# A change to a kernel

A Trainium2 kernel in Tile. Each change is traced through the code before it is run; then its result is given, and at the end why.

## The inputs

From the reference program:

~~~python
D_MODEL = 2048
BATCH = 1
SEQ = 256
DEPTH = 2
CHUNK = 64
Q_BLOCK = 128
N_MIXERS = 2
CONV_WIDTH = 31
N_HEADS = 16
QK_NOPE_DIM = 128
QK_ROPE_DIM = 64
V_HEAD_DIM = 128
Q_LORA_RANK = 512
KV_LORA_RANK = 512
D_FF = 4 * D_MODEL
ROPE_THETA = 10000.0
NORM_EPS = 1e-6
LN_EPS = 1e-5
N_CONV_LAYERS = (DEPTH + 1) // 2
N_MLA_LAYERS = DEPTH // 2
kernel_name = "hybrid_conformer_conv_mla_sqrelu_trunk"
_drawn_inputs = setup_inputs
def setup_inputs(seed: int = 0) -> dict:
    key = jax.random.key(seed)
    ks = iter(jax.random.split(key, 32))
    f32 = jnp.float32
    def dense(shape, fan_in):
        return jax.random.normal(next(ks), shape, f32) * (fan_in ** -0.5)
    def gain(shape):
        return 1.0 + 0.02 * jax.random.normal(next(ks), shape, f32)
    def bias(shape):
        return 0.02 * jax.random.normal(next(ks), shape, f32)
    Nc, Nm, D = N_CONV_LAYERS, N_MLA_LAYERS, D_MODEL
    x = jax.random.normal(next(ks), (BATCH, SEQ, D), f32)
    positions = jnp.broadcast_to(jnp.arange(SEQ, dtype=jnp.int32)[None, :], (BATCH, SEQ))
    return {
        "x": x,
        "positions": positions,
        "norm_mixer_g": gain((DEPTH, D)),
        "norm_mlp_g": gain((DEPTH, D)),
        "conv_w_pw1": dense((Nc, D, 2 * D), D),
        "conv_b_pw1": bias((Nc, 2 * D)),
        "conv_w_dw": dense((Nc, CONV_WIDTH, D), CONV_WIDTH),
        "conv_b_dw": bias((Nc, D)),
        "conv_ln_g": gain((Nc, D)),
        "conv_ln_b": bias((Nc, D)),
        "conv_w_pw2": dense((Nc, D, D), D),
        "conv_b_pw2": bias((Nc, D)),
        "mla_w_in": dense((Nm, D, Q_LORA_RANK + KV_LORA_RANK + QK_ROPE_DIM), D),
        "mla_q_norm_g": gain((Nm, Q_LORA_RANK)),
        "mla_kv_norm_g": gain((Nm, KV_LORA_RANK)),
        "mla_w_q_up": dense((Nm, Q_LORA_RANK, N_HEADS * (QK_NOPE_DIM + QK_ROPE_DIM)), Q_LORA_RANK),
        "mla_w_kv_up": dense((Nm, KV_LORA_RANK, N_HEADS * (QK_NOPE_DIM + V_HEAD_DIM)), KV_LORA_RANK),
        "mla_w_o": dense((Nm, N_HEADS * V_HEAD_DIM, D), N_HEADS * V_HEAD_DIM),
        "mlp_w1": dense((DEPTH, D, D_FF), D),
        "mlp_w2": dense((DEPTH, D_FF, D), D_FF),
        "final_norm_g": gain((D,)),
    }
def setup_inputs(seed=0):
    import zlib
    import numpy as np
    out = dict(_drawn_inputs(seed))
    spreads = {}
    factors = {'norm_mixer_g': 4.019,
     'conv_b_pw1': 4.105,
     'conv_ln_g': 3.94,
     'conv_ln_b': 4.626,
     'conv_b_pw2': 2.671,
     'mla_q_norm_g': 8.0,
     'mla_kv_norm_g': 8.0,
     'final_norm_g': 2.905}
    for name, (base, spread) in spreads.items():
        noise = np.random.default_rng([zlib.crc32(name.encode()), seed]).standard_normal(out[name].shape)
        drawn = base * np.exp(spread * noise) if base else spread * noise
        out[name] = __import__('jax').numpy.asarray(drawn.astype(out[name].dtype))
    for name, factor in factors.items():
        out[name] = (out[name] * factor).astype(out[name].dtype)
    return out
~~~

## The kernel

This version passes the check below. Parts that the changes do not touch are left out, as marked.

~~~python
import math
from contextlib import ExitStack
from fractions import Fraction
import concourse.bass as bass
import concourse.tile as tile
from concourse import mybir
from concourse._compat import with_exitstack
from concourse.masks import make_identity
F32 = mybir.dt.float32
F32R = mybir.dt.float32r
BF16 = mybir.dt.bfloat16
I32 = mybir.dt.int32
AF = mybir.ActivationFunctionType
ALU = mybir.AluOpType
AX = mybir.AxisListType
P = 128
D = 2048
KC = D // P
T = 2
S = T * P
FF = 4 * D
NB = 512
NNB = D // NB
W = 31
PAD = W - 1
H = 16
DN = 128
DR = 64
DV = 128
QR = 512
KR = 512
CHUNK = 64
PARTS = 4
PAD_CONST = 24
PAD_SMALL = 32
PAD_RIGHT = 48
PAD_KV = 8
PAD_O = 56
WB = 6
LOOK = WB // 2 - 1
LAST_PE = 22
SIDE = 2
LAST_SIDE = (3, 6, 4)
JOIN = 14
LEAD = 7
LOOK_UP = 5
REST = (16, 18, 22)
LAST_REST = (20, 17, 0)
FILL_AT = (5, 15)
MIX_ONE, MIX_FIRST, MIX_SECOND = (0, 2, 2, 1, 1, 2, 2, 2), (0, 2, 2, 1, 1, 2, 1, 1, 2), (2, 2, 1, 1, 2, 1, 1, 2)
N_S, N_G = 8, 4
SEVENS = tuple(((2, 3, 4, 5, 6, 7),) * 3 + (last,) for last in ((0, 2, 4), (0, 2)))
MADE = tuple(((0, 2, 1, 3, 4, 5, 6, 7),) * 3 + (last,) for last in ((0, 1, 2, 3, 5, 4, 6, 7), range(8)))
LATE_G = ((5, 6, 7), (4, 5, 6, 7))
N_WARM = 14
N_WARM_LN = (8, 26, 14)
EPS = 1e-6
LN_EPS = 1e-5
SCALE = (DN + DR) ** -0.5
NEG = -1.0e30
TWO_PI = 2.0 * math.pi
def two_pi_parts(n, bits=6):
    rest = Fraction("6.283185307179586476925286766559005768394338798750")
    parts, lsb = [], Fraction(1, 8)
    for _ in range(n):
        q = (rest // lsb) * lsb
        parts.append(float(q))
        rest -= q
        lsb /= 1 << bits
    return parts
PI_PARTS = two_pi_parts(9)
# ... lines 72 to 98 left out
):
    nc = tc.nc
    PSUM = bass.MemoryType.PSUM
    const = ctx.enter_context(tc.tile_pool(name="const", bufs=1))
    main = ctx.enter_context(tc.tile_pool(name="main", bufs=1))
    wpool = ctx.enter_context(tc.tile_pool(name="wpool", bufs=2))
    small = ctx.enter_context(tc.tile_pool(name="small", bufs=2))
    psum, psum_cx = {}, [ExitStack()]
    def repool(name, **banks):
        psum_cx[0].close()
        psum_cx[0] = ExitStack()
        psum.clear()
        for kind, n in banks.items():
            psum[kind] = psum_cx[0].enter_context(tc.tile_pool(name=kind + name, bufs=n, space=PSUM, reuse_waits="tile"))
    ctx.callback(lambda: psum_cx[0].close())
    const.tile([P, PAD_CONST], F32, name="pad_const")
    small.tile([P, PAD_SMALL], F32, tag="pad_small", name="pad_small", bufs=1)
    edge = ctx.enter_context(tc.tile_pool(name="edge", bufs=1, side="right"))
    pad_right = edge.tile([P, PAD_RIGHT], F32, name="pad_right")
    nc.gpsimd.memset(pad_right, 0.0)
    uid = [0]
    def nm(s):
        uid[0] += 1
        return f"{s}_{uid[0]}"
    def acc_tile():
        return psum["acc"].tile([P, NB], F32, tag="acc", name=nm("acc"))
    def tr_tile():
        return psum["tr"].tile([P, NB], F32, tag="tr", name=nm("tr")) if "tr" in psum else acc_tile()
    def load(srcs, nj, pool=None):
        shape = [P, nj, sum(src.shape[-1] for src in srcs)]
        if pool is None:
            raw = wpool.tile(shape, F32, tag="raw", name=nm("raw"), bufs=3)
        else:
            raw = pool.tile(shape, F32, tag="more", name=nm("raw"), bufs=1)
        at = 0
        for src in srcs:
            nc.sync.dma_start(raw[:, :, at : at + src.shape[-1]], src)
            at += src.shape[-1]
        return raw
    def split_half(raw, h, eng):
        _, nj, cols = raw.shape
        js = slice(h * nj // 2, (h + 1) * nj // 2)
        hi = wpool.tile([P, nj // 2, cols], F32R, tag="hi", name=nm("hi"), bufs=WB)
        lo = wpool.tile([P, nj // 2, cols], F32R, tag="lo", name=nm("lo"), bufs=WB)
        nc.scalar.activation(hi, raw[:, js, :], AF.Copy)
        eng.tensor_tensor(lo, raw[:, js, :], hi.bitcast(F32), op=ALU.subtract)
        return hi, lo
    def split(raw, eng):
        half = raw.shape[1] // 2
        parts = [split_half(raw, h, eng) for h in range(2)]
        def at_j(j):
            hi, lo = parts[j // half]
            return hi[:, j % half, :], lo[:, j % half, :]
        return at_j
    def load_split(srcs, nj):
        return split(load(srcs, nj), nc.vector)
    def rows(w, k0, nk, c0, n):
        return w[k0 * P : (k0 + nk) * P, c0 : c0 + n].rearrange(
            "(j p) n -> p j n", p=P
        )
    def mm3(ps, sh, sl, mh, ml, start, stop):
        nc.tensor.matmul(ps, sh, mh, start=start, stop=False)
        nc.tensor.matmul(ps, sl, mh, start=False, stop=False)
        nc.tensor.matmul(ps, sh, ml, start=False, stop=stop)
    def hi_part(ps, hi, scale=1.0):
        nc.scalar.activation(hi, ps, AF.Copy, scale=scale)
    def lo_part(ps, hi, lo, scale=None):
        if scale is None:
            nc.vector.tensor_tensor(lo, ps, hi.bitcast(F32), op=ALU.subtract)
        else:
            nc.vector.scalar_tensor_tensor(
                out=lo, in0=ps, scalar=scale, in1=hi.bitcast(F32), op0=ALU.mult, op1=ALU.subtract
            )
    def rsqrt(ms, n, eps, name):
        v = small.tile([P, n], F32, tag=f"v{name}", name=nm("v"))
        y = small.tile([P, n], F32, tag=f"y{name}", name=nm("y"))
        t = small.tile([P, n], F32, tag=f"t{name}", name=nm("t"))
        nc.vector.tensor_scalar(v, ms, scalar1=eps, scalar2=None, op0=ALU.add)
        nc.scalar.activation(t, v, AF.Sqrt)
        nc.vector.reciprocal(y, t)
        nc.vector.scalar_tensor_tensor(out=t, in0=y, scalar=-0.5, in1=y, op0=ALU.mult, op1=ALU.mult)
        nc.vector.tensor_tensor(t, t, v, op=ALU.mult)
        nc.vector.scalar_tensor_tensor(out=y, in0=t, scalar=1.5, in1=y, op0=ALU.add, op1=ALU.mult)
        return y
    def warm(fn):
        w = small.tile([P, 1], F32, tag="warm", name=nm("warm"))
        nc.scalar.activation(w, ident[:, 0:1], fn)
    def keep_warm(src, n):
        pt = acc_tile()
        for i in range(n):
            nc.tensor.transpose(pt[:, i % 4 * P : (i % 4 + 1) * P], src, ident)
    def rms_rstd(ssq, n_parts, dim, name):
        ms = small.tile([P, T], F32, tag=f"ms{name}", name=nm("ms"))
        if n_parts > 1:
            nc.vector.tensor_reduce(ms, ssq, axis=AX.X, op=ALU.add)
            nc.vector.tensor_scalar(ms, ms, scalar1=1.0 / dim, scalar2=None, op0=ALU.mult)
        else:
            nc.vector.tensor_scalar(ms, ssq[:, :, 0], scalar1=1.0 / dim, scalar2=None, op0=ALU.mult)
        return rsqrt(ms, T, EPS, name)
# ... lines 198 to 212 left out
    xs = main.tile([P, T, D], F32, name="xs")
# ... lines 214 to 221 left out
    ident = const.tile([P, P], F32, name="ident")
    make_identity(nc, ident)
    def stage_rows(pool, srcs, queue):
        stage = pool.tile([P, P], F32, tag="stage", name=nm("stage"), bufs=6)
        at = 0
        for v, r in srcs:
            queue.dma_start(stage[at : at + r, :], v.rearrange("a (c p) -> (a c) p", p=P))
            at += r
        return stage
    def turn(dst, stage):
        n = dst.shape[-1]
        pt = tr_tile()
        nc.tensor.transpose(pt[:, :n], stage[:n, :], ident[:n, :n])
        nc.vector.tensor_copy(dst, pt[:, :n])
    n_vecs, n_vecs2 = (sum(r for _, r in v) for v in (vec_rows, vec_rows2))
    vecs = const.tile([P, n_vecs], F32, name="vecs")
    vecs2 = const.tile([P, n_vecs2], F32, name="vecs2")
# ... lines 239 to 243 left out
    def right_pool(name, bufs):
        xt_cx[0].close()
        xt_cx[0] = ExitStack()
        return xt_cx[0].enter_context(tc.tile_pool(name=name, bufs=bufs, side="right", reuse_waits="tile"))
    ctx.callback(lambda: xt_cx[0].close())
    def open_xt(name):
        pool = right_pool(name, 1)
        xt[:] = [
            pool.tile([P, KC // NNB, 2 * S], F32R, name=nm("xt")) for _ in range(NNB)
        ]
    xhl = lambda k: xt[k // 4][:, k % 4, :]
    xh = lambda k: xhl(k)[:, :S]
    xl = lambda k: xhl(k)[:, S:]
    open_xt("xt0")
    scratch = main.tile([P, NB], F32, name="scratch")
    xh_kt = lambda k, t: xh(k)[:, t * P : (t + 1) * P]
    xl_kt = lambda k, t: xl(k)[:, t * P : (t + 1) * P]
    def residual_stage(last, gain, r_scale=None):
        ssq = small.tile([P, T, NNB], F32, tag="ssq", name=nm("ssq")) if last else None
        def add(n, ps, t):
            sl = slice(n * NB, (n + 1) * NB)
            if r_scale is None:
                nc.vector.tensor_tensor(xs[:, t, sl], ps[t], xs[:, t, sl], op=ALU.add)
            else:
                nc.vector.scalar_tensor_tensor(
                    out=xs[:, t, sl], in0=ps[t], scalar=r_scale[:, t : t + 1], in1=xs[:, t, sl],
                    op0=ALU.mult, op1=ALU.add,
                )
        def prepare(n, only=None):
            sl = slice(n * NB, (n + 1) * NB)
            if last:
                if gain is not None:
                    for j in range(2):
                        to_T(xs, 4 * n + 2 * j, xh, xl, gain)
                for t in range(T) if only is None else [only]:
                    nc.scalar.activation(scratch, xs[:, t, sl], AF.Square, accum_out=ssq[:, t, n : n + 1])
        return ssq, add, prepare
    def product_A(w, k_lo, nk, hi, lo, add, prepare, blocks=range(NNB), due=(), finish=None, before=None):
# ... lines 282 to 286 left out
            def products(u, t):
                for j in range(4):
                    k = 4 * u + j
                    mm3(ps[t], hi(k, t), lo(k, t), *wjs[u](j), k == 0, k == nk - 1)
# ... lines 291 to 314 left out
    NPAIR = FF // P // PARTS // 2
    A11, A22, A12, S3, S1, S2, S4 = range(7)
    class Unit:
        def __init__(self, src, nj, chunks):
            self.src, self.nj, self.chunks = src, nj, chunks
    class Chunk:
        def __init__(self, prep, run, after=(), now=None):
            self.prep, self.run, self.after, self.now, self.tight = prep, run, after, now, False
    def hi_lo(n):
        return [wpool.tile([P, n, NB], F32R, tag=c, name=nm(c), bufs=WB) for c in ("hi", "lo")]
    def split_into(parts, src):
        nc.scalar.activation(parts[0], src, AF.Copy)
        nc.vector.tensor_tensor(parts[1], src, parts[0].bitcast(F32), op=ALU.subtract)
    def stream(chunks, todo, pool):
        units = list(dict.fromkeys(unit for unit, _ in chunks))
        raws, parts, late, homes = {}, {}, [], {}
        def start(home):
            if len(raws) < len(units):
                unit = units[len(raws)]
                homes[unit] = home
                raws[unit] = load([unit.src], unit.nj, home)
        done = [0]
        def prep():
            n = done[0]
            if n == len(chunks):
                return
            done[0] += 1
            unit, c = chunks[n]
            held = late[:]
            late.clear()
            more = unit.chunks[c].prep(raws[unit], parts.setdefault(unit, {}))
            if more is not None:
                late.append(more)
            for fn in held:
                fn()
            if c == unit.last_read:
                start(homes[unit])
        for home in (None, None, None, pool):
            start(home)
        for n, (unit, c) in enumerate(chunks):
            chunk = unit.chunks[c]
            while done[0] < min(n + (LOOK_UP if chunk.tight else WB), len(chunks)):
                if todo:
                    todo.pop(0)()
                prep()
            if done[0] == len(chunks):
                while late:
                    late.pop(0)()
                for fn in todo[: 2 if n < len(chunks) - 1 else None]:
                    todo.remove(fn)
                    fn()
            chunk.run(parts[unit])
            if chunk.now is not None:
                chunk.now()
            todo += chunk.after
        while todo:
            todo.pop(0)()
    def mlp(layer, ssq, next_gain, finish=None, before=None, last_w1=None):
        w1, w2 = mlp_w1[layer], mlp_w2[layer]
        r2 = small.tile([P, T], F32, tag="r2", name=nm("r2"))
        made_stage, pre, first_tiles = [], [], {}
        def u_tile():
            return first_tiles.pop("u", None) or mp.tile([P, 2, 2 * S], F32, tag="U", name=nm("U"), bufs=2)
        def f_tile():
            return first_tiles.pop("f", None) or mp.tile([P, 8, P], F32, tag="W", name=nm("W"), bufs=1)
        def up_units(hs, q, p, extra):
            sevens = SEVENS[layer][q]
            held = {}
            def up_unit(b):
                ps = []
                def chunk(h):
                    def prep(raw, parts):
                        parts[h] = [a.rearrange("p a (j n) -> p (a j) n", n=P) for a in hi_lo(2)]
                        split_into(parts[h], raw[:, 8 * h : 8 * h + 8, :])
                    def run(parts):
                        if not ps:
                            ps.append(acc_tile())
                        wh, wl = parts.pop(h)
                        for j in range(8):
                            k = 8 * h + j
                            nc.tensor.matmul(ps[0], wh[:, j, :], xhl(k), start=k == 0, stop=False)
                            nc.tensor.matmul(ps[0][:, :S], wl[:, j, :], xh(k), start=False, stop=k == KC - 1)
                    def out():
                        if b == 0:
                            held["u"] = u_tile()
                        nc.scalar.activation(held["u"][:, b, :], ps[0], AF.Copy)
                    if h == 0:
                        return Chunk(prep, run)
                    return Chunk(prep, run, [add, square, forms, part] + extra if b == 1 else [], now=out)
                unit = Unit(rows(w1, 0, KC, ((q * NPAIR + p) * 2 + b) * P, P), KC, [chunk(h) for h in range(2)])
                unit.last_read = 1
                return unit
            def add():
                v = held["u"][:, :, :S]
                nc.vector.tensor_tensor(v, v, held["u"][:, :, S:], op=ALU.add)
            def square():
                v = held["u"][:, :, :S]
                nc.scalar.activation(v, v, AF.Relu)
                if p in sevens:
                    held["f"] = f = f_tile()
                    nc.scalar.activation(f[:, 0:4, :].rearrange("p (b t) n -> p b (t n)", b=2), v, AF.Square)
                    held["src"], shape, tag, n = f[:, 1:8, :], [P, 7, P], "s", N_S
                else:
                    nc.scalar.activation(v, v, AF.Square)
                    held["src"], shape = v, [P, 2, S]
                    tag, n = ("s", N_S) if q == PARTS - 1 and p in LATE_G[layer] else ("g", N_G)
                held["hl"] = [mp.tile(shape, F32R, tag=tag + c, name=nm(tag + c), bufs=n) for c in "hl"]
            def forms():
                if p in sevens:
                    f = held["f"]
                    nc.vector.tensor_tensor(
                        f[:, 4:6, :], f[:, 0:1, :].broadcast_to([P, 2, P]), f[:, 1:3, :], op=ALU.subtract
                    )
                    nc.vector.tensor_tensor(f[:, 6, :], f[:, 1, :], f[:, 5, :], op=ALU.subtract)
                    nc.vector.tensor_tensor(f[:, 7, :], f[:, 3, :], f[:, 6, :], op=ALU.subtract)
            def part():
                hs[p] = held["hl"]
                split_into(hs[p], held["src"])
            return [up_unit(b) for b in range(2)]
        def down_units(hs, q, n2, held, final):
# ... lines 435 to 446 left out
            def xs_add(n, src, t):
                sl = slice(n * NB, (n + 1) * NB)
                nc.vector.scalar_tensor_tensor(
                    out=xs[:, t, sl], in0=src, scalar=r2[:, t : t + 1], in1=xs[:, t, sl], op0=ALU.mult, op1=ALU.add
                )
            def mm(name, sh, sl, mh, ml, stop):
                if name not in banks:
                    banks[name] = acc_tile()
                mm3(banks[name], sh, sl, mh, ml, name not in seen, stop)
                seen.add(name)
            def plain(p, k, part, n, t):
                gh, gl = (a[:, k, t * P : (t + 1) * P] for a in hs[p])
                bs = n - na
                mm(outs[t, n], gh, gl, part[0][:, bs, :], part[1][:, bs, :], (final or (t, n) == (0, na)) and p == last_plain and k == 1)
            def early():
                while todo:
                    todo.pop(0)()
                s1, s5 = (a[:, i, :] for a in [u_tile()] for i in range(2))
                uv = mp.tile([P, 2, NB], F32, tag="W", name=nm("W"), bufs=1)
                u, v = uv[:, 0, :], uv[:, 1, :]
                def first():
                    nc.scalar.activation(s1, banks["P1"], AF.Copy)
                    nc.scalar.activation(s5, banks["Q5"], AF.Copy)
                    nc.vector.tensor_tensor(u, s1, banks["Q6"], op=ALU.subtract)
                    nc.vector.tensor_tensor(v, u, banks["Q7"], op=ALU.subtract)
                def second():
                    xs_add(nb, s1, 1)
                    xs_add(nb, v, 0)
                def third():
                    nc.vector.tensor_tensor(u, s5, u, op=ALU.subtract)
                    nc.vector.tensor_tensor(v, s5, v, op=ALU.subtract)
                def fourth():
                    xs_add(na, u, 1)
                    xs_add(na, v, 0)
                return [first, second, third, fourth]
            def end():
                if not final:
                    xs_add(na, banks.pop("Q0"), 0)
                    seen.remove("Q0")
                    return
                for t, n in ((0, nb), (1, nb), (1, na), (0, na)):
                    xs_add(n, banks[outs[t, n]], t)
                if last:
                    pre.extend((prepare, n) for n in (na, nb))
            def finale():
                before(nssq)
                for t in range(T):
                    for n in (nb, na):
                        for p, parts in kept:
                            for k in range(2):
                                plain(p, k, parts[k], n, t)
                        xs_add(n, banks[outs[t, n]], t)
                        prepare(n, t)
                    finish(nssq, t)
            def next_prepare():
                if pre:
                    fn, n = pre.pop(0)
                    fn(n)
            def plain_unit(p):
                def chunk(k):
                    def prep(raw, parts):
                        parts[k] = hi_lo(2)
                        split_into(parts[k], raw[:, k, :].rearrange("p (b n) -> p b n", b=2))
                    def run(parts):
                        if tail and p >= NPAIR - 3:
                            if k == 0:
                                kept.append((p, parts))
                            if p == last_plain and k == 1:
                                finale()
                            return
                        for t in range(T):
                            for n in (na, nb):
                                plain(p, k, parts[k], n, t)
                    after = []
                    if p == NPAIR - 2 and last and n2 == NNB // 2 - 1:
                        after = [next_prepare]
                    if k == 1 and p == last_plain and not tail:
                        return Chunk(prep, run, now=end)
                    return Chunk(prep, run, after)
                return [chunk(k) for k in range(2)], 1
            def seven_unit(p):
                x, tt = [], []
                gh_gl = lambda f: (a[:, f, :] for a in hs[p])
                def run(names):
                    def fn(parts):
                        for name, f, key, i in names:
                            part = parts[key]
                            mm(name, *gh_gl(f), part[0][:, i, :], part[1][:, i, :],
                               final and p == last_seven and name in ("P1", "Q5", "Q6", "Q7"))
                    return fn
                def one(raw, parts):
                    x.append(raw.rearrange("p j (b n) -> p (j b) n", b=2))
                    tt.append(mp.tile([P, 2, NB], F32, tag="T", name=nm("T"), bufs=1))
                    parts["one"] = hi_lo(1)
                    nc.vector.tensor_tensor(
                        tt[0], x[0][:, 0:1, :].broadcast_to([P, 2, NB]), x[0][:, 1:3, :], op=ALU.add
                    )
                    split_into(parts["one"], x[0][:, 1:2, :])
                def two(raw, parts):
                    parts["two"] = hi_lo(2)
                    split_into(parts["two"], x[0][:, 2:4, :])
                def t13(raw, parts):
                    parts["t13"] = hi_lo(2)
                    split_into(parts["t13"], tt[0])
                    for i in range(2):
                        nc.vector.tensor_tensor(tt[0][:, i, :], tt[0][:, 0, :], x[0][:, 2 + i, :], op=ALU.add)
                def t24(raw, parts):
                    parts["t24"] = hi_lo(2)
                    return lambda: split_into(parts["t24"], tt[0])
                return [
                    Chunk(one, run([("P1", A11, "one", 0)])),
                    Chunk(two, run([("Q3", S4, "two", 0), ("P2", A12, "two", 1)])),
                    Chunk(t13, run([("Q5", S1, "t13", 0), ("Q7", S3, "t13", 1)])),
                    Chunk(
                        t24, run([("Q6", S2, "t24", 0), ("P4", A22, "t24", 1)]),
                        now=todo_early if final and p == last_seven else None,
                    ),
                ], 2
            def todo_early():
                first, *others = early()
                first()
                todo[:0] = others
            made = []
            for p in range(NPAIR):
                chunks, last_read = seven_unit(p) if p in sevens else plain_unit(p)
                unit = Unit(rows(w2, 2 * (q * NPAIR + p), 2, na * NB, 2 * NB), 2, chunks)
                unit.last_read = last_read
                made.append(unit)
            return made
        with ExitStack() as cx:
            mp = cx.enter_context(tc.tile_pool(name=f"mp{layer}", bufs=1, reuse_waits="tile"))
            todo, chunks = [], []
            def norm():
                r = rms_rstd(ssq, NNB, D, "n")
                nc.vector.tensor_tensor(r2, r, r, op=ALU.mult)
            def put(unit, cs=None):
                chunks.extend((unit, c) for c in (range(len(unit.chunks)) if cs is None else cs))
            def ups(hs, q):
                end = norm if q == 0 else last_w1 if q == PARTS - 1 else None
                return [
                    unit for p in MADE[layer][q]
                    for unit in up_units(hs, q, p, [end] if p == MADE[layer][q][-1] and end is not None else [])
                ]
            hs, run, begun = {}, ({}, set()), False
            for unit in ups(hs, 0):
                put(unit)
            for q in range(PARTS):
                now, hs = hs, {}
                more = ups(hs, q + 1) if q < PARTS - 1 else []
                for n2 in ((0, 1) if q % 2 else (1, 0)):
                    final = q == PARTS - 1 or n2 == 1 - q % 2
                    units = down_units(now, q, n2, run, final)
                    order = SEVENS[layer][q]
                    plain = [p for p in range(NPAIR) if p not in order]
# ... lines 601 to 618 left out
                    if final:
                        run = ({}, set())
            with tc.manual_schedule():
                first_tiles.update(u=u_tile(), f=f_tile())
                stream(chunks, todo, mp)
            return made_stage[0][0], [lambda fn=fn, n=n: fn(n) for fn, n in pre]
    with ExitStack() as cx:
        cv = cx.enter_context(tc.tile_pool(name="cv", bufs=1, reuse_waits="tile"))
        cv2 = cx.enter_context(tc.tile_pool(name="cv2", bufs=2, reuse_waits="tile"))
# ... lines 628 to 631 left out
        NW = W * KC // 4
        w_dw = cv.tile([P, W * KC], F32, name="w_dw")
        vecs_rows = stage_rows(cv, vec_rows, nc.scalar)
        xn = cv.tile([P, T, D], F32, tag="tok", name="xn")
        b2 = cv.tile([P, D], F32, name="b2")
        cn = cv.tile([P, T, D], F32, tag="tok", name="cn")
        sh = cv.tile([P, KC, S], F32R, name="sh")
        sl_ = cv.tile([P, KC, S], F32R, name="sl_")
        stats = cv.tile([P, T, KC // 2, 6], F32, name="stats")
        UC = 2
        NU = UC * KC
        raws, wjs = {}, {}
        def conv_load(n):
            if n < NU:
                c, k = n // UC, n % UC * 8
                raws[n] = load(
                    [rows(conv_w_pw1[0], k, 8, c * P, P), rows(conv_w_pw1[0], k, 8, D + c * P, P)], 8
                )
            elif n < NU + KC // 2:
                raws[n] = load([rows(conv_w_pw2[0], 2 * (n - NU), 2, 0, 2 * NB)], 2)
        def conv_half(n, h):
            if n < NU + KC // 2:
                wjs[n, h] = split_half(raws[n], h, nc.gpsimd if 0 < n + h and (n, h) < (NU + 1, 1) else nc.vector)
        def conv_split(n):
            conv_half(n, 0)
            conv_half(n, 1)
        def conv_w(n, j):
            half = raws[n].shape[1] // 2
            hi, lo = wjs[n, j // half]
            return hi[:, j % half, :], lo[:, j % half, :]
        def conv_mm(c, k0, nk=4):
            for k in range(k0, k0 + nk):
                wh, wl = conv_w(UC * c + k // 8, k % 8)
                for b in range(2):
                    bs = slice(b * P, (b + 1) * P)
                    o = pss[c][b][:, :S]
                    nc.tensor.matmul(o, wh[:, bs], xh(k), start=k == 0, stop=False)
                    nc.tensor.matmul(o, wh[:, bs], xl(k), start=False, stop=False)
                    nc.tensor.matmul(o, wl[:, bs], xh(k), start=False, stop=k == KC - 1)
        pss, ubs, pcs, cas, cts, sides, left = {}, {}, {}, {}, {}, {}, {}
        rest = lambda c: LAST_REST[c - KC + 3] if c > KC - 4 else REST[min(c, 2)]
        n_side = lambda c: LAST_SIDE[c - KC + 3] if c > KC - 4 else SIDE
        tap = lambda c, w: w_dw[:, w * KC + c : w * KC + c + 1]
        def sum_tile():
            return psum["sum"].tile([P, NB], F32, tag="sum", name=nm("sum"))
        def ca_part(c):
            if c // 2 not in cas:
                cas[c // 2] = cv2.tile([P, 2 * S], F32, tag="ca", name=nm("ca"))
            return cas[c // 2][:, c % 2 * S : (c % 2 + 1) * S]
        def glu(c):
            ub = ubs[c] = cv2.tile([P, PAD + S], F32, tag="ub", name=nm("ub"), bufs=3)
            (nc.vector if c == KC - 1 else nc.gpsimd).memset(ub[:, 0:PAD], 0.0)
            sg = cv2.tile([P, S], F32, tag="sg", name=nm("sg"), bufs=1)
# ... lines 685 to 690 left out
            else:
                vb = cv2.tile([P, S], F32, tag="vb", name=nm("vb"), bufs=1)
                nc.scalar.activation(vb, va[:, :S], AF.Identity, bias=b_pw1[:, c : c + 1])
                nc.gpsimd.tensor_tensor(ub[:, PAD:], vb, sg, op=ALU.mult)
        def product(c, w):
            pr = cv2.tile([P, S], F32, tag="tp", name=nm("tp"), bufs=sum(LAST_SIDE))
            nc.scalar.activation(pr, ubs[c][:, w : w + S], AF.Copy, scale=tap(c, w))
            return pr
        def diag(c, w):
            dg = cv2.tile([P, P], F32, tag="dg", name=nm("dg"), bufs=LAST_PE)
            nc.scalar.activation(dg, ident, AF.Copy, scale=tap(c, w))
            return dg
        dgs, last_sum, turns = [], [], {}
        def last_products(w0, w1):
            for w in range(w0, w1):
                nc.tensor.matmul(
                    last_sum[0], dgs[w], ubs[KC - 1][:, w : w + S], start=w == 0, stop=w == LAST_PE - 1
                )
        def start_sum(c):
# ... lines 710 to 724 left out
            left[c] = list(range(w + n, W))
            left[c].insert(min(JOIN, len(left[c]) - 1), None)
        def side_sum(c):
            ps = sides[c]
            step = 1
            while step < len(ps):
                for i in range(0, len(ps) - step, 2 * step):
                    nc.gpsimd.tensor_tensor(ps[i], ps[i], ps[i + step], op=ALU.add)
                step *= 2
        def dve_tap(c):
# ... lines 735 to 745 left out
            if not left[c]:
                if c == KC - 1:
                    half = cv2.tile([P, S], F32, tag="half", name=nm("half"), bufs=1)
# ... lines 749 to 757 left out
        def dve_taps(c, fill):
            n, last = 0, turns.get("last")
            lead = 0 if c in (0, KC - 1) else LEAD
            while sum(len(v) for v in left.values()) > rest(c):
                ready = [k for k in sorted(left) if left[k] and (k < c or n >= lead)]
                if not ready:
                    break
                if ready[-1] == KC - 1 and len(left[KC - 1]) == 1 and len(ready) > 1:
                    ready.pop()
                k = next((k for k in ready[:2] if k != last), None)
# ... lines 768 to 779 left out
        def to_tokens(c):
            if c % 2 == 0:
                cts[c // 2] = acc_tile() if c == KC - 2 else tr_tile()
            ct = cts[c // 2]
            for t in range(T):
                q = 2 * t + c % 2
                nc.tensor.transpose(
                    ct[:, q * P : (q + 1) * P], ca_part(c)[:, t * P : (t + 1) * P], ident
                )
        def ln_stats(c):
            fill = []
            if c % 2 == 1:
                ct = cts[c // 2]
                for t in range(T):
                    fill.append(
                        lambda t=t: nc.vector.bn_stats(stats[:, t, c // 2, :], ct[:, t * S : (t + 1) * S])
                    )
                fill.append(lambda: nc.scalar.activation(
                    cn[:, :, (c - 1) * P : (c + 1) * P], ct.rearrange("p (t n) -> p t n", t=T), AF.Copy
                ))
            return fill
# ... lines 801 to 803 left out
        for i in range(4):
            w_rows.append(cv.tile([P, P], F32, tag="stage", name=nm("stage"), bufs=6))
# ... lines 806 to 810 left out
        with tc.manual_schedule():
            warm(AF.Sqrt)
            xst = cv.tile([P, NNB, 6], F32, name="xst")
            xsq = cv.tile([P, 2], F32, name="xsq")
            xmv = cv.tile([P, 2], F32, name="xmv")
            ms0 = cv.tile([P, T], F32, name="ms0")
# ... lines 817 to 830 left out
            def norm0(n):
                for t in range(T):
                    nc.vector.tensor_scalar(
                        xn[:, t, n * NB : (n + 1) * NB], xs[:, t, n * NB : (n + 1) * NB],
                        scalar1=r0[:, t : t + 1], scalar2=None, op0=ALU.mult,
                    )
            def turn0(n):
                for j in range(2):
                    pt = acc_tile() if n == 2 else sum_tile() if n == 1 or j == 1 else None
                    to_T(xn, 4 * n + 2 * j, xh, xl, g_mix[0], pt)
# ... lines 841 to 863 left out
            for c in range(1, KC + 1):
# ... lines 865 to 867 left out
                fill = ln_stats(c - 4 if c < KC else KC - 3) if c > 3 else []
                fill, copies = fill[:T], fill[T:]
                if c < KC:
                    pss[c] = [acc_tile() for _ in range(2)]
# ... lines 872 to 882 left out
                else:
# ... lines 884 to 887 left out
                    conv_load(n + 4)
                for f in copies:
                    f()
                if c < KC:
                    conv_mm(c, 8)
                    if c > KC - 4:
                        dgs.extend(diag(KC - 1, w) for w in range(len(dgs), min(len(dgs) + 8, LAST_PE)))
                    if c > 2:
                        to_tokens(c - 3)
# ... lines 897 to 904 left out
            mv = small.tile([P, T, 2], F32, tag="mv", name=nm("mv"))
# ... lines 906 to 911 left out
            def ln_norm(jj):
                ks = slice(2 * jj * P, (2 * jj + 2) * P)
                for t in range(T):
                    nc.vector.tensor_scalar(
                        cn[:, t, ks], cn[:, t, ks], scalar1=mv[:, t, 0:1], scalar2=rl[:, t : t + 1],
                        op0=ALU.subtract, op1=ALU.mult,
                    )
            def ln_swish(jj):
# ... lines 920 to 935 left out
                nc.vector.tensor_tensor(sl_[:, ks, :], sp, sh[:, ks, :].bitcast(F32), op=ALU.subtract)
            sh_kt = lambda k, t: sh[:, k, t * P : (t + 1) * P]
            sl_kt = lambda k, t: sl_[:, k, t * P : (t + 1) * P]
            NP = KC // 2
            for jj in range(3):
# ... lines 941 to 963 left out
        ssq, add, prepare = residual_stage(True, g_mlp[0])
# ... lines 965 to 968 left out
    HR = DR // 2
    with tc.tile_pool(name="rt", bufs=1, reuse_waits="tile") as rt:
        pos_i = rt.tile([P, T], I32, name="pos_i")
        nc.scalar.dma_start(pos_i, positions[0].rearrange("(t p) -> p t", p=P))
        pos = rt.tile([P, T], F32, name="pos")
        nc.vector.tensor_copy(pos, pos_i)
        fr = rt.tile([P, HR], F32, name="fr")
        nc.scalar.dma_start(fr, inv_freq[0:1, :].partition_broadcast(P))
        an = rt.tile([P, T, HR], F32, name="an")
        for t in range(T):
            nc.vector.tensor_scalar(an[:, t, :], fr, scalar1=pos[:, t : t + 1], scalar2=None, op0=ALU.mult)
        MAGIC = 1.5 * 2.0**23
        BIG = 2048.0
        k1 = rt.tile([P, T, HR], F32, name="k1")
        k2 = rt.tile([P, T, HR], F32, name="k2")
        an2 = rt.tile([P, T, HR], F32, name="an2")
        def turns(dst, src, unit):
            nc.vector.tensor_scalar(
                dst, src, scalar1=1.0 / (TWO_PI * unit), scalar2=MAGIC, op0=ALU.mult, op1=ALU.add
            )
            nc.vector.tensor_scalar(dst, dst, scalar1=MAGIC, scalar2=unit, op0=ALU.subtract, op1=ALU.mult)
        def off(dst, src, k, i):
            nc.vector.scalar_tensor_tensor(
                out=dst, in0=k, scalar=-PI_PARTS[i], in1=src, op0=ALU.mult, op1=ALU.add
            )
# ... lines 994 to 1010 left out
        nc.vector.tensor_scalar(
            an, an, scalar1=3.1415925, scalar2=-3.1415925, op0=ALU.min, op1=ALU.max
        )
        sin = const.tile([P, T, HR], F32, name="sin")
        cos = const.tile([P, T, HR], F32, name="cos")
# ... lines 1016 to 1020 left out
    with ExitStack() as cx:
        at = cx.enter_context(tc.tile_pool(name="at", bufs=1, reuse_waits="tile"))
        at2 = cx.enter_context(tc.tile_pool(name="at2", bufs=2, reuse_waits="tile"))
        def rope(dst, src, t, nh, eng):
            a, b = src[:, :, 0:HR], src[:, :, HR:DR]
            cb = cos[:, t : t + 1, :].broadcast_to([P, nh, HR])
            sb = sin[:, t : t + 1, :].broadcast_to([P, nh, HR])
            m = [at2.tile([P, 4, HR], F32, tag=f"m{i}", name=nm("m"), bufs=1)[:, :nh, :] for i in range(4)]
            eng.tensor_tensor(m[0], a, cb, op=ALU.mult)
            eng.tensor_tensor(m[1], b, sb, op=ALU.mult)
            eng.tensor_tensor(m[2], b, cb, op=ALU.mult)
            eng.tensor_tensor(m[3], a, sb, op=ALU.mult)
            eng.tensor_tensor(dst[:, :, 0:HR], m[0], m[1], op=ALU.subtract)
            eng.tensor_tensor(dst[:, :, HR:DR], m[2], m[3], op=ALU.add)
        HG = 4
        NG = H // HG
        DQ = DN + DR
        NKV = (KR + DR) // 2
        NJ = 4
        wq4 = mla_w_q_up[0].rearrange("(j p) (h n) -> p j h n", p=P, n=DQ)
        units, pieces = [], {}
        def unit(key, srcs, shape):
            pieces[key] = len(units)
            units.append((srcs, shape))
        for u in range(KC // 2):
# ... lines 1046 to 1048 left out
        def kv_unit(g, i):
            unit(("kvu", g, i), [rows(mla_w_kv_up[0], 0, NJ, (g * HG + 2 * i) * (DN + DV), 2 * (DN + DV))],
                 [P, NJ, 2 * (DN + DV)])
        def q_units(g):
            hs = slice(g * HG, (g + 1) * HG)
            qn = ("qn", g), [wq4[:, j : j + 1, hs, :DN] for j in range(NJ)], [P, NJ, HG * DN]
            qp = ("qp", g), [wq4[:, j : j + 1, hs, DN:] for j in range(NJ)], [P, NJ, HG * DR]
            for u in (qn, qp) if g == 1 else (qp, qn):
                unit(*u)
# ... lines 1058 to 1069 left out
        def u_load(n):
            if n < len(units):
                srcs, shape = units[n]
                raw = raws[n] = wpool.tile(shape, F32, tag="raw", name=nm("raw"), bufs=3)
                for i, src in enumerate(srcs):
                    dst = raw if len(srcs) == 1 else raw[:, i : i + 1, :]
                    if len(src.shape) == 4:
                        dst = dst.rearrange("p j (h n) -> p j h n", h=src.shape[2])
                    nc.sync.dma_start(dst, src)
        def u_split(n, h):
            if n < len(units):
                parts[n, h] = split_half(raws[n], h, nc.vector)
        def w_at(key, j):
            n = pieces[key]
            half = units[n][1][1] // 2
            hi, lo = parts[n, j // half]
            return hi[:, j % half, :], lo[:, j % half, :]
        def start_unit(key, h):
            n = pieces[key]
            pending.append((n + LOOK, h))
        pending = []
        def prefetch(n=9):
            while pending and n > 0:
                n -= 1
                u, h = pending.pop(0)
                u_split(u, h)
                if h == 1:
                    u_load(u + 3)
        pad_kv = at.tile([P, PAD_KV], F32, name="pad_kv")
        nc.gpsimd.memset(pad_kv, 0.0)
        kvh = at.tile([P, KR // P, S], F32R, name="kvh")
        kvl = at.tile([P, KR // P, S], F32R, name="kvl")
        qh = at.tile([P, QR // P, S], F32R, name="qh")
        ql = at.tile([P, QR // P, S], F32R, name="ql")
        kpA = at.tile([P, S], F32R, name="kpA")
        kpB = at.tile([P, S], F32R, name="kpB")
        qpB = [at.tile([P, HG, S], F32R, name=f"qpB{i}") for i in range(2)]
# ... lines 1107 to 1117 left out
        pad_o = at.tile([P, PAD_O], F32, name="pad_o")
        nc.gpsimd.memset(pad_o, 0.0)
        oh = at.tile([P, H, S], F32R, name="oh")
        ol = at.tile([P, H, S], F32R, name="ol")
        kvh_k, kvl_k, qh_k, ql_k = (lambda k, a=a: a[:, k, :] for a in (kvh, kvl, qh, ql))
        def squares(src, dim):
            sq = small.tile([P, T, 1], F32, tag="sq", name=nm("sq"))
            for t in range(T):
                nc.scalar.activation(scratch, src[:, t, :dim], AF.Square, accum_out=sq[:, t, :])
            return sq
        def normed(src, dim, sq):
            rr = rms_rstd(sq, 1, dim, "m")
            for t in range(T):
                nc.vector.tensor_scalar(
                    src[:, t, :dim], src[:, t, :dim], scalar1=rr[:, t : t + 1], scalar2=None, op0=ALU.mult
                )
        gp = []
        kTs, vvs, qTs, qps, qpAs = {}, {}, {}, {}, {}
        def parts_tile(tag):
            return [gp[0].tile([P, HG, S], F32R, tag=tag + c, name=nm(tag + c)) for c in "hl"]
        def in_parts(o, parts, i):
            hi_part(o, parts[0][:, i, :])
            lo_part(o, parts[0][:, i, :], parts[1][:, i, :])
        def kv_piece(g, i, c):
            key = ("kvu", g, i)
            if i == 0 and c == 0:
                kTs[g] = parts_tile("kT")
                vvs[g] = gp[0].tile([P, T, HG * DV], F32, tag="vv", name=nm("vv"))
# ... lines 1146 to 1179 left out
        def qp_piece(g, t):
# ... lines 1181 to 1189 left out
            qp = at2.tile([P, HG, DR], F32, tag="qp", name=nm("qp"))
            rope(qp, qr, t, HG, nc.gpsimd)
            hl = qps[g, t] = at2.tile([P, HG, 2, DR], F32R, tag="qhl", name=nm("qhl"))
            later.append([4 if g == 0 else 3, lambda: qp_parts(qp, hl)])
        later = []
        def piece(work):
            due = list(later)
            work()
            for e in due:
                e[0] -= 1
                if e[0] == 0:
                    later.remove(e)
                    e[1]()
        def qp_parts(qp, hl):
            hi_part(qp, hl[:, :, 0, :])
            nc.gpsimd.tensor_tensor(hl[:, :, 1, :], qp, hl[:, :, 0, :].bitcast(F32), op=ALU.subtract)
        def qp_turn(g, m):
# ... lines 1207 to 1214 left out
            if m == 0:
                qpAs[g] = gp[0].tile([P, HG, S], F32R, tag="qpA", name=nm("qpA"))
# ... lines 1217 to 1220 left out
        def kv_work(g):
            return [lambda i=i, c=c: kv_piece(g, i, c) for i in range(HG // 2) for c in range(4)]
        def q_work(g):
            qn = [lambda i=i: qn_piece(g, i) for i in range(HG)]
            qp = [lambda t=t: qp_piece(g, t) for t in range(T)]
            return qn + qp if g == 1 else qp + qn
        def group_work(g):
            kv = kv_work(g)
            return q_work(g) + kv
        sides = [(0, 0, P), (1, P, S)]
        scs, prs, zss, pTs = {}, {}, {}, {}
        def scores(h):
            g, i = divmod(h, HG)
            ss = scs[h] = acc_tile()
            mx = at2.tile([P, T], F32, tag="mx", name=nm("mx"))
            zs = zss[h] = at2.tile([P, T], F32, tag="zs", name=nm("zs"))
            pr = prs[h] = at2.tile([P, 3 * P], F32, tag="pr", name=nm("pr"))
# ... lines 1238 to 1252 left out
        def weights(h):
            pr, zs = prs[h], zss.pop(h)
            nc.vector.reciprocal(zs, zs)
            for t, at_, n in sides:
                q = pr[:, at_ : at_ + n]
                nc.vector.tensor_scalar(q, q, scalar1=zs[:, t : t + 1], scalar2=None, op0=ALU.mult)
        def weights_turn(h):
            pr = prs.pop(h)
            pt = tr_tile()
            for b in range(3):
                nc.tensor.transpose(pt[:, b * P : (b + 1) * P], pr[:, b * P : (b + 1) * P], ident)
            pT = pTs[h] = gp[0].tile([P, 3 * P], F32, tag="pT", name=nm("pT"))
            nc.scalar.activation(pT, pt[:, : 3 * P], AF.Copy)
        def values(h):
            g, i = divmod(h, HG)
            pT = pTs.pop(h)
            vs = slice(i * DV, (i + 1) * DV)
            o = acc_tile()[:, :S]
            nc.tensor.matmul(o, vvs[g][:, 0, vs], pT[:, :S], start=True, stop=False)
            nc.tensor.matmul(o[:, P:], vvs[g][:, 1, vs], pT[:, S:], start=False, stop=True)
            hi_part(o, oh[:, h, :])
            lo_part(o, oh[:, h, :], ol[:, h, :])
        oh_kt = lambda k, t: oh[:, k, t * P : (t + 1) * P]
        ol_kt = lambda k, t: ol[:, k, t * P : (t + 1) * P]
        ps_o = []
        def o_piece(k):
            m, j = divmod(k, 2)
            if k == 0:
                ps_o.extend([[acc_tile() for _ in range(T)] for _ in range(2)])
            start_unit(("o", m), j)
            wh, wl = w_at(("o", m), j)
            for b in range(2):
                bs = slice(b * NB, (b + 1) * NB)
                for t in range(T):
                    mm3(ps_o[b][t], oh_kt(k, t), ol_kt(k, t), wh[:, bs], wl[:, bs], k == 0, k == H - 1)
        with tc.manual_schedule():
# ... lines 1289 to 1294 left out
            ckv = at.tile([P, T, KR + DR], F32, tag="cx", name="ckv")
# ... lines 1296 to 1315 left out
            for k in range(KC):
# ... lines 1317 to 1325 left out
                if k == 3:
                    normed(ckv, KR, sq)
                    kps = []
                    for t in range(T):
                        kp = at2.tile([P, 1, DR], F32, tag="kp", name=nm("kp"), bufs=1)
                        rope(kp, ckv[:, t : t + 1, KR:], t, 1, nc.vector)
                        hhl = at2.tile([P, 3, DR], F32R, tag="hhl", name=nm("hhl"))
# ... lines 1333 to 1347 left out
            cq = at.tile([P, T, QR], F32, tag="cx", name="cq")
# ... lines 1349 to 1376 left out
            for g in range(NG):
                for i in range(HG):
                    h = g * HG + i
                    n = -(-len(work) // (HG - i))
                    todo, work = work[:n], work[n:]
                    scores(h)
                    piece(todo.pop(0))
                    prefetch(1)
                    piece(todo.pop(0))
                    if h > 0:
                        weights_turn(h - 1)
# ... lines 1388 to 1392 left out
                    prefetch(1)
                    for w in todo:
                        piece(w)
                        prefetch(1)
                if g + 2 < NG:
                    work = group_work(g + 2)
                elif g + 2 == NG:
                    work = [lambda k=k: o_piece(k) for k in range(H - HG)]
            weights_turn(H - 1)
            values(H - 2)
# ... lines 1403 to 1409 left out
        ssq, add, prepare = residual_stage(True, g_mlp[1])
# ... lines 1411 to 1415 left out
    def load_gain():
        fp = right_pool("fin", 1)
        fin["g"] = gf = fp.tile([P, D], F32, name="gf")
        nc.scalar.dma_start(gf, final_norm_g.rearrange("(a n) -> a n", a=1).partition_broadcast(P))
    def gained(t, n):
        sl = slice(n * NB, (n + 1) * NB)
        nc.vector.tensor_tensor(xs[:, t, sl], xs[:, t, sl], fin["g"][:, sl], op=ALU.mult)
    def finish(ssq, t):
        v = small.tile([P, 1], F32, tag="msf", name=nm("ms"))
        w = small.tile([P, 1], F32, tag="wsf", name=nm("ws"))
        y = small.tile([P, 1], F32, tag="ysf", name=nm("ys"))
        q = small.tile([P, 1], F32, tag="qsf", name=nm("qs"))
        n = NNB - 1
        nc.vector.scalar_tensor_tensor(
            out=part[t], in0=ssq[:, t, n : n + 1], scalar=1.0 / D, in1=part[t], op0=ALU.mult, op1=ALU.add
        )
        n = NNB - 2
        nc.vector.tensor_scalar(v, ssq[:, t, n : n + 1], scalar1=1.0 / D, scalar2=part[t], op0=ALU.mult, op1=ALU.add)
        nc.scalar.activation(w, v, AF.Sqrt)
        nc.vector.reciprocal(y, w)
# ... lines 1436 to 1438 left out
        for n in range(NNB):
# ... lines 1440 to 1446 left out
            nc.sync.dma_start(out[0, t * P : (t + 1) * P, n * NB : (n + 1) * NB], ob)
    part = []
    def before(ssq):
        for t in range(T):
            m = small.tile([P, 1], F32, tag="msp", name=nm("msp"))
            nc.vector.tensor_reduce(m, ssq[:, t, : NNB // 2], axis=AX.X, op=ALU.add)
            nc.vector.tensor_scalar(m, m, scalar1=1.0 / D, scalar2=EPS, op0=ALU.mult, op1=ALU.add)
            part.append(m)
            for n in range(NNB // 2):
                gained(t, n)
    mlp(1, ssq, None, finish, before, load_gain)
_INS = [
# ... lines 1459 to 1462 left out
def kernel(**inputs):
# ... lines 1464 to 1470 left out
    for name, a in given.items():
        arrays[f"in_{name}"] = a
        args.append(nc.dram_tensor(f"in_{name}", a.shape, mybir.dt.from_np(a.dtype), kind="ExternalInput").ap())
    args.append(nc.dram_tensor("out_0", (1, S, D), F32, kind="ExternalOutput").ap())
# ... lines 1475 to 1479 left out
~~~

## The check

Each version is built for the chip and then run in the instruction-level simulator with its race detector on. The run must end, and the outputs must be finite and agree with the reference within bounds. A version can fail by a data race, a semaphore race, a deadlock, NaN or inf, wrong values, a read of memory that it has not written, or a refusal by the build. The simulator fills memory that was never written with NaN and refuses most reads of bytes that still belong to an earlier tile. Tile gives a tile its slot at its first write; tiles of one tag take their slots in the order in which the code first writes them, while other ready work may be reordered; a deadlock over slots is found when the kernel is built.

## Change 1, to the kernel above

~~~diff
--- before.py
+++ after.py
@@ -354,7 +354,7 @@
         for n, (unit, c) in enumerate(chunks):
             chunk = unit.chunks[c]
             while done[0] < min(n + (LOOK_UP if chunk.tight else WB), len(chunks)):
-                if todo:
+                for _ in range(min(len(todo), 2 if len(todo) > 4 else 1)):
                     todo.pop(0)()
                 prep()
             if done[0] == len(chunks):
@@ -400,7 +400,7 @@
                         nc.scalar.activation(held["u"][:, b, :], ps[0], AF.Copy)
                     if h == 0:
                         return Chunk(prep, run)
-                    return Chunk(prep, run, [add, square, forms, part] + extra if b == 1 else [], now=out)
+                    return Chunk(prep, run, [add, lambda: None, square, forms, part] + extra if b == 1 else [], now=out)
                 unit = Unit(rows(w1, 0, KC, ((q * NPAIR + p) * 2 + b) * P, P), KC, [chunk(h) for h in range(2)])
                 unit.last_read = 1
                 return unit
@@ -464,9 +464,10 @@
                 s1, s5 = (a[:, i, :] for a in [u_tile()] for i in range(2))
                 uv = mp.tile([P, 2, NB], F32, tag="W", name=nm("W"), bufs=1)
                 u, v = uv[:, 0, :], uv[:, 1, :]
-                def first():
+                def copies():
                     nc.scalar.activation(s1, banks["P1"], AF.Copy)
                     nc.scalar.activation(s5, banks["Q5"], AF.Copy)
+                def first():
                     nc.vector.tensor_tensor(u, s1, banks["Q6"], op=ALU.subtract)
                     nc.vector.tensor_tensor(v, u, banks["Q7"], op=ALU.subtract)
                 def second():
@@ -478,7 +479,7 @@
                 def fourth():
                     xs_add(na, u, 1)
                     xs_add(na, v, 0)
-                return [first, second, third, fourth]
+                return [copies, first, second, third, fourth]
             def end():
                 if not final:
                     xs_add(na, banks.pop("Q0"), 0)
@@ -563,8 +564,8 @@
                     ),
                 ], 2
             def todo_early():
-                first, *others = early()
-                first()
+                copies, *others = early()
+                copies()
                 todo[:0] = others
             made = []
             for p in range(NPAIR):
~~~

### Trace

1. The hunks.
 - `stream`: each trip of the `while` pops two entries when `len(todo) > 4`, otherwise at most one.
 - `up_units`: the list after the `b == 1` unit gains `lambda: None` behind `add`. It drives tags U, W, s, g.
 - `early`: the two ACT reads of banks P1 and Q5 become `copies`. `first` keeps the DVE reads of Q6 and Q7 and writes W.
 - `early` returns five functions.
 - `todo_early` runs only `copies` at once and puts `first, second, third, fourth` at the front of `todo`.

2. Can the pop loop run off the list? The trip count is `min(len(todo), ...)`, fixed before popping: 0 at length 0, 1 at 1 to 4, 2 at 5. The queued functions printed do not take from `todo`; `next_prepare` takes from `pre`. `todo_early` runs as `chunk.now`, outside this loop. No index error.

3. Does the no-op delay `part`, which sets `hs[p]`? Starting empty, the old list of four gave `part` on the fourth trip. The new list of five goes (add, no-op), square, forms, part: again the fourth. With `norm` there are six entries: (add, no-op), square, forms, part, norm. That is the fifth trip, as before, so `r2` keeps its place. With one older entry, length 6 goes (old, add), no-op, square, forms, part: fifth, as before.

4. What if early's functions are still queued? When the up unit ends one trip after early, `second, third, fourth` plus five make 8: pairs, pairs, then four singles, with `part` on the sixth trip; formerly `third, fourth` plus four gave the sixth too. Ending two trips later: 7, 5, 3, with `part` on the fifth; formerly the fifth. Ending three trips later: `fourth` plus five gives the fifth; formerly the fourth. So one case slips by one trip.

5. Can that slip leave `hs[p]` missing? `hs[p]` is read by the next quarter's down units. `final` below q = 3 is `n2 == 1 - q % 2`: q = 0 visits (1, 0), q = 1 visits (0, 1), so early falls in the first of the two passes. At q = 3 `more` is empty. A second pass of several units stands between the slip and the reader, and pair 7, made last, stands near the end of the reading order. The interleaving lines are left out, but the structure leaves wide room.

6. Are Q6 and Q7 overwritten before `first` reads them? Tile tracks those reads and holds the banks until they finish. The closure keeps its own `banks`, so `run = ({}, set())` does not redirect it. Could the held banks starve PE? `copies` frees P1 and Q5 at once. The next chunk is preceded by a trip that pops `first`, unless a change to `tight` skips it (6 ahead becomes 5 ahead). Even then a remaining plain bank and one up accumulator fit the two freed banks. The other pass's new banks come only after the plain chunks. No cycle appears.

7. Tag W, one buffer: `uv` now gets its slot in `first`. Could another W tile come between? `early` drained `todo`, and later `square` calls are appended behind `fourth`, the last reader of `uv`. Order stays uv, then f. Tag U, two buffers: `copies` writes s1 and s5 immediately; their last reader is `third`, one trip later than before. A pair half-finished at that moment holds the other U slot; the next pair's `out` comes after that pair's remaining chunks and its own, and the doubled pops speed the release. Closed.

8. Values: is `u` complete before use? `first` writes u and v, `second` adds v before `third` overwrites it, `fourth` adds last. The sequence is unchanged, and Tile supplies the DVE waits that the Trainium skill's VectorE page requires for same-engine read-after-write.

9. Can `finale` square xs before `fourth`? Layer 1, q = 3 has sevens (0, 2) and six plain pairs, twelve chunks. If they follow the sevens, four trips empty the queue; near the end, `todo[:2]` pops two per chunk. `end` may precede `fourth`, but both only add to xs, and its queued `prepare` calls run in the following pass, whose own early drains `todo`, or after `stream` empties it.

10. The riskiest new access is the deferred DVE read of Q6 and Q7. It is closed by `todo[:0] = others` together with the pop before the next `chunk.run`. The unprinted interleaving leaves slight doubt about the one-trip slip. No fault was found; the forecast is a pass.

Verdict before the run: it passes the check (chance of passing: 90 in 100).

### Result

The version passed the check.

## Why change 1 passed

A near version deadlocked:

~~~text
DeadlockException: Deadlock detected!
Tile U_558_4328 (needed by I-4329, InstActivation from kernel.py::400) is waiting for a slot of tag 'U' of pool 'mp0' (bufs=2); all of that tag's slots are held by U_528_4136, U_543_4234.
Tile raw_561_4336 (needed by I-4337, InstDMACopy from kernel.py::135) is waiting for a slot of tag 'more' of pool 'mp0' (bufs=1); all of that tag's slots are held by raw_531_4142.
If the tiles on a line above must be live at the same time, raise bufs= for their tag or give some of them another tag.
  line 1476, in kernel: with tile.TileContext(nc) as tc:
~~~

From that version to this one:

~~~diff
--- before.py
+++ after.py
@@ -355,5 +355,5 @@
             chunk = unit.chunks[c]
             while done[0] < min(n + (LOOK_UP if chunk.tight else WB), len(chunks)):
-                if todo:
+                for _ in range(min(len(todo), 2 if len(todo) > 4 else 1)):
                     todo.pop(0)()
                 prep()
~~~

The pressure point is the back-to-back up units of the first quarter. One pair is two units of two chunks, so it gets four trips of the `while` before the next pair queues its list. The list now has five entries: `[add, lambda: None, square, forms, part]`. With `2 if len(todo) > 4 else 1`, five entries go as (add, no-op), square, forms, part: four trips, no backlog.

The near version differs only in `if todo:`, one pop per trip, so one entry is left over per pair. In the order `0, 2, 1, 3, 4`, the first `out` of pair 4 comes two trips after pair 3 queued its list. By this count six entries remain: `part` of pair 1 and all five of pair 3. Pair 1 is not in `sevens`, so its `part` still reads its U tile. Both slots are held, and the ACT activation waiting for U stands ahead of the code that would release them.

That fits the message: U_558 waits for U_528 and U_543, with `raw` of tag `more` stuck as well. The pair numbers are likely, since the message names only tiles; names spaced by 15, and by 30 for `more`, agree. The rule comes from the message, the manual schedule and the code. The deadlock is found at build time.

On a chip. No chip run of this version is shown, and a pass in the simulator leaves that open.

The trace in hindsight. The forecast was right. Step 3 decided it: its recount of five entries in four trips is the fact that matters. It never set that beside the four chunks of a pair, so it did not say why four trips are enough. Step 7 looked at tag U mainly around `early`, and closed it with "the doubled pops speed the release", without finding the up-only run where single pops fail.

Step 5's distance to the reader, step 6's bank count and step 9's order of chunks rest on left-out interleaving lines. The pass settles, for this build and simulator run, the doubts about the one-trip slip, the held Q6 and Q7 banks and the late `fourth`.

To carry over. When entries are added to a work list drained by a fixed number of pops per chunk, compare entries with pops per period, and follow any backlog to the last reader of each tile in a small tag.
